# A change to a kernel

A Trainium2 kernel in Tile. Each change is traced through the code before it is run; then its result is given, and at the end why.

## The inputs

From the reference program:

~~~python
D_MODEL = 1024
BATCH = 1
SEQ = 1024
DEPTH = 1
N_MIXERS = 4
HEAD_DIM = 64
N_Q_HEADS = D_MODEL // HEAD_DIM
N_KV_HEADS = 4
GQA_GROUP = N_Q_HEADS // N_KV_HEADS
ATTN_Q_DIM = N_Q_HEADS * HEAD_DIM
ATTN_KV_DIM = N_KV_HEADS * HEAD_DIM
ATTN_IN_DIM = ATTN_Q_DIM + 2 * ATTN_KV_DIM
SWA_WINDOW = 128
SWA_BLOCK = 128
MOBA_BLOCK = 256
MOBA_TOP_K = 3
MOBA_Q_CHUNK = 64
GLA_HEADS = 4
GLA_KEY_DIM = D_MODEL // (2 * GLA_HEADS)
GLA_VAL_DIM = D_MODEL // GLA_HEADS
GLA_GATE_RANK = 16
GLA_GATE_TEMP = 16.0
GLA_IN_DIM = 2 * GLA_HEADS * GLA_KEY_DIM + 2 * GLA_HEADS * GLA_VAL_DIM + GLA_GATE_RANK
HGRN_EXPAND = 128
HGRN_HEADS = D_MODEL // HGRN_EXPAND
HGRN_KEY_DIM = HGRN_EXPAND
HGRN_VAL_DIM = D_MODEL // HGRN_HEADS
HGRN_IN_DIM = 4 * D_MODEL
LIN_CHUNK = 64
D_FF = ((8 * D_MODEL + 3 * 256 - 1) // (3 * 256)) * 256
RMS_EPS = 1e-6
kernel_name = 'hybrid_swa_moba_gla_hgrn2_trunk'
_drawn_inputs = setup_inputs
def setup_inputs(seed: int = 0) -> dict:
    key = jax.random.key(seed)
    ks = jax.random.split(key, 20)
    n_a, n_b, n_c, n_d = [(DEPTH - kind + N_MIXERS - 1) // N_MIXERS for kind in range(N_MIXERS)]
    def normal(k, shape):
        return jax.random.normal(k, shape, jnp.float32)
    def dense(k, shape, fan_in):
        return normal(k, shape) * (fan_in ** -0.5)
    def gain(k, shape):
        return 1.0 + 0.02 * normal(k, shape)
    return {
        'x': normal(ks[0], (BATCH, SEQ, D_MODEL)),
        'norm_mix': gain(ks[1], (DEPTH, D_MODEL)),
        'norm_ffn': gain(ks[2], (DEPTH, D_MODEL)),
        'swa_w_in': dense(ks[3], (n_a, D_MODEL, ATTN_IN_DIM), D_MODEL),
        'swa_sinks': 0.5 * normal(ks[4], (n_a, N_Q_HEADS)),
        'swa_w_out': dense(ks[5], (n_a, ATTN_Q_DIM, D_MODEL), ATTN_Q_DIM),
        'moba_w_in': dense(ks[6], (n_b, D_MODEL, ATTN_IN_DIM), D_MODEL),
        'moba_w_out': dense(ks[7], (n_b, ATTN_Q_DIM, D_MODEL), ATTN_Q_DIM),
        'gla_w_in': dense(ks[8], (n_c, D_MODEL, GLA_IN_DIM), D_MODEL),
        'gla_w_decay_up': dense(ks[9], (n_c, GLA_GATE_RANK, GLA_HEADS * GLA_KEY_DIM), GLA_GATE_RANK),
        'gla_b_decay': 0.1 * normal(ks[10], (n_c, GLA_HEADS * GLA_KEY_DIM)),
        'gla_out_norm': gain(ks[11], (n_c, GLA_VAL_DIM)),
        'gla_w_out': dense(ks[12], (n_c, GLA_HEADS * GLA_VAL_DIM, D_MODEL), GLA_HEADS * GLA_VAL_DIM),
        'hgrn_w_in': dense(ks[13], (n_d, D_MODEL, HGRN_IN_DIM), D_MODEL),
        'hgrn_lb_logits': 0.5 * normal(ks[14], (DEPTH, HGRN_HEADS * HGRN_KEY_DIM)),
        'hgrn_out_norm': gain(ks[15], (n_d, HGRN_VAL_DIM)),
        'hgrn_w_out': dense(ks[16], (n_d, HGRN_HEADS * HGRN_VAL_DIM, D_MODEL), HGRN_HEADS * HGRN_VAL_DIM),
        'ffn_w_gate_up': dense(ks[17], (DEPTH, D_MODEL, 2 * D_FF), D_MODEL),
        'ffn_w_down': dense(ks[18], (DEPTH, D_FF, D_MODEL), D_FF),
        'final_norm': gain(ks[19], (D_MODEL,)),
    }
def setup_inputs(seed=0):
    import zlib
    import numpy as np
    out = dict(_drawn_inputs(seed))
    spreads = {}
    factors = {'norm_mix': 5.393, 'norm_ffn': 3.905, 'final_norm': 22.731, 'swa_sinks': 33.859}
    for name, (base, spread) in spreads.items():
        noise = np.random.default_rng([zlib.crc32(name.encode()), seed]).standard_normal(out[name].shape)
        drawn = base * np.exp(spread * noise) if base else spread * noise
        out[name] = __import__('jax').numpy.asarray(drawn.astype(out[name].dtype))
    for name, factor in factors.items():
        out[name] = (out[name] * factor).astype(out[name].dtype)
    return out
~~~

## The kernel

This version passes the check below. Parts that the changes do not touch are left out, as marked.

~~~python
from contextlib import ExitStack
import numpy as np
import concourse.bass as bass
import concourse.tile as tile
from concourse import mybir
from concourse._compat import with_exitstack
from concourse.masks import make_identity
F32 = mybir.dt.float32
F32R = mybir.dt.float32r
AF = mybir.ActivationFunctionType
ALU = mybir.AluOpType
PSUM = bass.MemoryType.PSUM
DRAM = bass.MemoryType.DRAM
P = 128
T = 1024
D = 1024
NT = T // P
NK = D // P
HD = 64
NH = 16
NKV = 4
G = NH // NKV
FF = 2816
NF = FF // P
# ... lines 25 to 27 left out
def trunk_kernel(
# ... lines 29 to 37 left out
    w_dn: bass.AP,
    norm_fin: bass.AP,
    out: bass.AP,
):
# ... lines 42 to 46 left out
    w_dn = w_dn[0]
    out = out[0]
    def f(ap):
        return ap.bitcast(F32)
    def split(hi, lo, src, hi_eng, lo_eng):
        if hi_eng is nc.scalar:
            nc.scalar.activation(hi, src, AF.Copy)
        else:
            hi_eng.tensor_copy(hi, src)
        lo_eng.tensor_tensor(lo, src, f(hi), ALU.subtract)
    const = ctx.enter_context(tc.tile_pool(name="const", bufs=1))
    hpool = ctx.enter_context(tc.tile_pool(name="hpool", bufs=1))
    rows = ctx.enter_context(tc.tile_pool(name="rows", bufs=1, side="right", reuse_waits="tile"))
    wp = ctx.enter_context(tc.tile_pool(name="wp", bufs=3, side="right"))
    dram = ctx.enter_context(tc.tile_pool(name="scratch", bufs=1, space=DRAM))
    psg = ctx.enter_context(tc.tile_pool(name="psum_g", bufs=4, space=PSUM))
    psa = ctx.enter_context(tc.tile_pool(name="psum_a", bufs=4, space=PSUM))
    ident = const.tile([P, P], F32, name="ident")
    small = const.tile([P, 2 + 2 * NH + 8], F32, name="small")
    sink_bc, sink_neg = (small[:, 2 + i * NH : 2 + (i + 1) * NH] for i in range(2))
    qscale = small[:, 2 + 2 * NH :]
# ... lines 68 to 74 stand in the diff
        off = (n % 2) * P
        return HH[:, n // 2, :, p * G : (p + 1) * G, off : off + P]
    def row(name, tag):
        return rows.tile([P, D], F32, tag=tag, name=name, bufs={"xa": 4, "xb": 2, "wbc": 1}[tag])
    def stats(name):
        return rows.tile([P, 4], F32, tag="ssq", name=name, bufs=4)
    class Norm:
        def __init__(self, t, xt, w_row, key):
            self.t, self.xt, self.w_row, self.key = t, xt, w_row, key
        def scale(self, halves=False):
            key = f"{self.key}_{self.t}"
            self.xn = row(f"xn_{key}", "xb")
            ssq = stats(f"ssq_{key}")
            if halves:
                h = D // 2
                nc.scalar.activation(self.xn[:, :h], self.xt[:, :h], AF.Square, accum_out=ssq[:, 0:1])
                nc.vector.scalar_tensor_tensor(
                    self.xn[:, h:], self.xt[:, h:], 1.0, self.xt[:, h:], ALU.mult, ALU.mult, accum_out=ssq[:, 3:4]
                )
                nc.gpsimd.tensor_tensor(ssq[:, 0:1], ssq[:, 0:1], ssq[:, 3:4], ALU.add)
            else:
                nc.scalar.activation(self.xn, self.xt, AF.Square, accum_out=ssq[:, 0:1])
            nc.gpsimd.tensor_scalar(ssq[:, 1:2], ssq[:, 0:1], 1.0 / D, EPS, ALU.mult, ALU.add)
            nc.gpsimd.tensor_tensor(ssq[:, 2:3], ssq[:, 1:2], small[:, 0:1], ALU.pow)
            self.r = ssq[:, 2:3]
        def apply(self, parts=1):
            w = D // parts
            for i in range(parts):
                s = slice(i * w, i * w + w)
# ... lines 104 to 106 left out
        def transpose(self):
            self.pts = []
            for b in range(2):
                pt = psa.tile([P, 4, P], F32, tag="a", name=f"pt_{self.key}_{self.t}_{b}")
# ... lines 111 to 113 left out
                self.pts.append(pt)
        def store(self):
            slot, off = hslot(self.t)
            for b in range(2):
                hi = slot[:, 0, 4 * b : 4 * b + 4, off : off + P]
                lo = slot[:, 1, 4 * b : 4 * b + 4, off : off + P]
                split(hi, lo, self.pts[b], nc.scalar, nc.vector)
    class Weights:
        def __init__(self):
            self.jobs, self.nl, self.ns, self.lo = [], 0, 0, {}
            self.target, self.held = 0, False
        def add(self, key, shape, loader, lo_eng, alloc=None):
            alloc = alloc or (lambda shape, name: wp.tile(shape, F32R, tag="wc", name=name, bufs=3))
            self.jobs.append((key, shape, loader, lo_eng, alloc))
        def load(self, upto):
            while self.nl < min(upto, len(self.jobs)):
                key, shape, loader, _, _ = self.jobs[self.nl]
                raw = wp.tile([P] + shape, F32, tag="raw", name=f"raw_{key}", bufs=3)
                loader(raw)
                self.lo[self.nl] = raw
                self.nl += 1
        def split(self, upto):
            while self.ns < min(upto, len(self.jobs)):
                self.load(self.ns + 1)
                key, shape, _, lo_eng, alloc = self.jobs[self.ns]
                w = alloc([P, 2] + shape, f"wc_{key}")
                split(w[:, 0], w[:, 1], self.lo[self.ns], nc.scalar, lo_eng)
                self.lo[self.ns] = w
# ... lines 142 to 147 left out
        def get(self, i):
            self.split(i + 1)
            return self.lo[i]
    W = Weights()
    def cols(src, c0, cn=P):
        def go(raw):
            nc.sync.dma_start(raw, src[:, c0 : c0 + cn].rearrange("(k p) n -> p k n", p=P))
        return go
    def wo_rows(c, nh, raw):
        p, g = c // G, c % G
        for par in range(2):
            r0 = ((2 * p + par) * G + g) * HD
            nc.sync.dma_start(
                raw[par * HD : (par + 1) * HD],
                w_out[r0 : r0 + 2 * HD, nh * 512 : nh * 512 + 512].rearrange("(c d) n -> d c n", d=HD),
            )
    for half in range(2):
        for i in range(10):
            c0 = D + i * P if i < 2 else (i - 2) * P
            W.add(f"c{half}_{i}", [NK, P], cols(w_in, c0), nc.gpsimd)
    def add_wo(key, c, nh, eng, alloc=None):
        jobs[key, c // 2] = len(W.jobs)
        W.add(f"{key}_{nh}_{c}", [2, 512], lambda raw: wo_rows(c, nh, raw), eng, alloc)
    jobs = {}
    for nh in range(2):
        for c in range(0, 8, 2):
            add_wo(f"o0{nh}", c, nh, nc.gpsimd)
    for key, engs in (("oA", (nc.vector, nc.vector)), ("oB", (nc.vector, nc.gpsimd))):
        for c in range(0, 8, 2):
            for nh in range(2):
                add_wo(f"{key}{nh}", c, nh, engs[nh])
    class Stream:
        def __init__(self, gen):
            self.gen, self.late, self.done = gen, [], False
        def tick(self):
            ready = [e for e in self.late if e[0] <= 0]
            self.late = [[e[0] - 1, e[1]] for e in self.late if e[0] > 0]
            for e in ready:
                e[1]()
        def run(self, n):
            for _ in range(n):
                try:
                    delayed = next(self.gen)
                except StopIteration:
                    self.done = True
                    break
                if delayed:
                    self.late.append([6, delayed])
                self.tick()
        def finish(self):
            while not self.done:
# ... lines 199 to 202 left out
    def gemm_steps(ps, wc, half, ahead, delayed):
        hh = HH[:, 2 * half : 2 * half + 2]
        n = 0
        for k in range(NK):
            for wl, hl in ((0, 0), (0, 1), (1, 0)):
                nc.tensor.matmul(
                    ps, wc[:, wl, k], hh[:, :, hl, k, :], start=(n == 0), stop=(n == 3 * NK - 1)
# ... lines 210 to 214 left out
    vpool_cm = tc.tile_pool(name="vpool", bufs=1)
    vpool = vpool_cm.__enter__()
    VV = vpool.tile([P, NT, 2, 4, HD], F32R, name="VV")
    kpool_cm = tc.tile_pool(name="kpool", bufs=1, side="right")
    kpool = kpool_cm.__enter__()
    KH = kpool.tile([P, NKV, T], F32R, name="KH")
    KL = kpool.tile([P, NKV, T], F32R, name="KL")
    early_cm = tc.tile_pool(name="early", bufs=1)
    early = early_cm.__enter__()
    new_qst = [lambda name: early.tile([P, 2, 4, P], F32R, tag="qst", name=name, bufs=2)]
    def slope(h):
        return float(np.exp2(np.float32(-8.0 * (h + 1) / NH)))
    def qkv_steps(half):
        for i in range(10):
            ts_ = slice(half * 512, half * 512 + 512)
            j = half * 10 + i
            wc = W.get(j)
            ps = psg.tile([P, 512], F32, tag="g", name=f"pc_{half}_{i}")
            def evac(i=i, ps=ps, ts_=ts_):
                if i < 2:
                    for par in range(2):
                        r = slice(par * HD, par * HD + HD)
                        r2 = slice((1 - par) * HD, (1 - par) * HD + HD)
                        kv = 2 * i + par
                        nc.scalar.activation(KH[r, kv, ts_], ps[r], AF.Copy)
                        nc.vector.tensor_tensor(KL[r, kv, ts_], ps[r], f(KH[r, kv, ts_]), ALU.subtract)
# ... lines 241 to 243 left out
                kv, gp = (i - 2) // 2, (i - 2) % 2
                qst = new_qst[0](f"qst_{half}_{i}")
                pv = ps.rearrange("p (n q) -> p n q", n=4)
                qsc = qscale[:, i - 2 : i - 1]
                nc.scalar.activation(qst[:, 0], pv, AF.Copy, scale=qsc)
                nc.vector.scalar_tensor_tensor(qst[:, 1], pv, qsc, f(qst[:, 0]), ALU.mult, ALU.subtract)
                for gi in range(2):
                    src = f(qst[gi * HD : (gi + 1) * HD])
                    for hl in range(2):
                        row = hl if kv % 2 == 0 else 1 - hl
                        dst = q_dram[half][kv][row * HD : (row + 1) * HD, :, gp * 2 + gi]
                        nc.sync.dma_start(dst, src[:, hl])
            yield from gemm_steps(ps, wc, half, lambda j=j: W.want(j + 3), evac)
# ... lines 257 to 259 left out
    def load_x(t):
        xts[t] = row(f"x_{t}", "xa")
# ... lines 262 to 264 left out
    wv_raw = [wp.tile([P, 4, 256], F32, tag="raw", name=f"wv_raw_{i}", bufs=3) for i in range(2)]
# ... lines 266 to 292 left out
    def v_mm(t, part, order):
# ... lines 294 to 296 left out
        seq = [(0, hl, 4 * kh + k) for kh in range(2) for hl in range(2) for k in range(4)]
# ... lines 298 to 305 left out
        for par in range(2):
            nc.scalar.activation(vt[:, :, par, par, :], pv[:, :, par, :], AF.Copy)
        for par in range(2):
# ... lines 309 to 371 left out
    class Unit:
# ... lines 373 to 386 left out
        def scores(self):
            n, kv, b0, key = self.n, self.kv, self.b0, self.key
# ... lines 389 to 391 left out
            self.tt = att.tile([P, G, 2 * P], F32, tag="t", name=f"t_{key}", bufs=3)
            self.st = att.tile([P, 6, G], F32, tag="st", name=f"st_{key}", bufs=4)
            st = self.st
            for gp in range(2):
                ps = psa.tile([P, 2, 2 * P], F32, tag="a", name=f"s_{key}_{gp}")
# ... lines 397 to 407 left out
        def exps(self):
            st, b0 = self.st, self.b0
# ... lines 410 to 417 left out
        def normalise(self):
            st, b0 = self.st, self.b0
# ... lines 420 to 437 left out
        def values(self):
            self.po = psa.tile([P, G, P], F32, tag="a", name=f"po_{self.key}")
            cnt = 0
            for pr, blk in self.prs:
                for hl in range(2):
                    nc.tensor.matmul(
                        self.po,
                        VV[:, blk, self.p].rearrange("p (a b) d -> p a b d", a=2)[:, self.par],
# ... lines 446 to 450 left out
        def store_hi(self):
            slot = o_slot(self.n, self.p)
            nc.scalar.activation(slot[self.rows, 0], self.po[self.rows], AF.Copy)
        def store_lo(self):
            slot = o_slot(self.n, self.p)
            rows, orow = self.rows, self.orow
            nc.vector.tensor_tensor(slot[rows, 1], self.po[rows], f(slot[rows, 0]), ALU.subtract)
            nc.vector.tensor_tensor(slot[rows, 1], f(slot[rows, 1]), self.po[orow], ALU.add)
# ... lines 459 to 461 left out
    while not s0.done:
# ... lines 463 to 467 left out
    class Queue:
        def __init__(self):
            self.now, self.at = 0, []
        def put(self, when, step):
            self.at.append((self.now + when, len(self.at), step))
        def tick(self):
            self.now += 1
            ready = [e for e in self.at if e[0] <= self.now]
            self.at = [e for e in self.at if e[0] > self.now]
            for e in sorted(ready, key=lambda e: e[:2]):
                e[2]()
        def flush(self):
            while self.at:
                self.tick()
    def v4(ap):
        return ap.rearrange("p (k n) -> p k n", k=4)
# ... lines 484 to 488 left out
    def add_x(t, nh, ps):
        s = slice(nh * 512, nh * 512 + 512)
        nc.vector.tensor_tensor(xr[t][:, s], ps, xr[t][:, s], ALU.add)
    def square(t, nh, ps):
        s = slice(nh * 512, nh * 512 + 512)
        nc.scalar.activation(ps if t > 5 else junk, xr[t][:, s], AF.Square, accum_out=st2[t][:, nh : nh + 1])
    def store_x2(t, *halves):
        for nh in halves:
            s = slice(nh * 512, nh * 512 + 512)
            nc.sync.dma_start(x2_dram[t][:, s], xr[t][:, s])
    def rstd(t):
        st = st2[t]
        nc.gpsimd.tensor_scalar(st[:, 2:3], st[:, 0:1], 1.0 / D, EPS, ALU.mult, ALU.add)
        nc.gpsimd.tensor_scalar(st[:, 3:4], st[:, 1:2], 1.0 / D, st[:, 2:3], ALU.mult, ALU.add)
        nc.gpsimd.tensor_tensor(st[:, 2:3], st[:, 3:4], small[:, 0:1], ALU.pow)
# ... lines 504 to 507 left out
    def n_block(j, b):
        lo, up = slice(0, 512), slice(512, 1024)
        rows_, s = {"al": (0, lo), "au": (0, up), "bu": (1, up), 1: (0, lo), 3: (1, lo), 2: (1, up), 4: (0, up)}[b]
        src = t2_rows(j) if b == 2 else xn[2 * j + rows_][:, s]
        n = slice(j * P, j * P + P)
        a_, b_ = slice(0, P), slice(P, 2 * P)
        dst = {
            "al": lambda: HH[:, j, :, :4, a_], "au": lambda: HH[:, j, :, 4:, a_], "bu": lambda: HH[:, j, :, 4:, b_],
            3: lambda: HH[:, j, :, :4, b_], 1: lambda: HT[5][:, :, :, n], 2: lambda: HT[6][:, :, :, n],
            4: lambda: HT[4][:, :, :, n],
        }[b]()
        pt = psa.tile([P, 4, P], F32, tag="a", name=f"pt_b_{j}_{b}")
        for i in range(4):
            nc.tensor.transpose(pt[:, i, :], src[:, i * P : (i + 1) * P], ident)
        nc.scalar.activation(dst[:, 0], pt, AF.Copy)
        lows[j, b] = dst, pt
    lows = {}
    def n_low(j, b):
        dst, pt = lows.pop((j, b))
        nc.vector.tensor_tensor(dst[:, 1], pt, f(dst[:, 0]), ALU.subtract)
# ... lines 528 to 532 left out
    def n_sum(j, b, eng):
        xa, xb = xn[2 * j], xn[2 * j + 1]
        al, au, bl, bu, t2 = xa[:, :512], xa[:, 512:], xb[:, :512], xb[:, 512:], t2_rows(j)
        dst, p, q = {1: (al, bl, al), 3: (bl, bu, bl), 2: (t2, bu, al), 4: (au, au, t2)}[b]
        eng.tensor_tensor(dst, p, q, ALU.subtract)
    extra = {}
    def att_iter(i, stream, per):
# ... lines 540 to 544 left out
        def more(k):
            for fn in extra.get((i, k), ()):
# ... lines 547 to 552 left out
        more(0)
# ... lines 554 to 564 left out
        more(1)
# ... lines 566 to 570 left out
        more(2)
# ... lines 572 to 579 left out
    def wo_step_mm(pss, wt, half, c, nh, ci):
        p, g = c // G, c % G
        n = 0
        for i in range(4):
            o = o_slot(4 * half + i, p)
# ... lines 585 to 590 left out
    def out0_steps():
        for nh in range(2):
            pss = [psg.tile([P, 512], F32, tag="g", name=f"mo_0_{nh}_{i}") for i in range(4)]
            for c2 in range(4):
                j = 20 + nh * 4 + c2
                wt = W.get(j)
                for ci in range(2):
                    c = 2 * c2 + ci
                    for n in wo_step_mm(pss, wt, 0, c, nh, ci):
# ... lines 600 to 604 left out
                        if c == 7 and n % 3 == 0:
                            add_x(t, nh, pss[t])
                            yield lambda t=t, nh=nh, ps=pss[t]: square(t, nh, ps)
                        else:
                            yield None
        pss = [psg.tile([P, 512], F32, tag="g", name=f"mo_1_{i}") for i in range(4)]
        for c2 in range(4):
            for nh in range(2):
                j = 28 + c2 * 2 + nh
                wt = W.get(j)
                for ci in range(2):
                    c = 2 * c2 + ci
                    for i in range(2):
                        o = o_slot(4 + i, c // G)
                        ps = pss[2 * i + nh]
                        for n, (a, b) in enumerate(((0, 0), (0, 1), (1, 0))):
                            nc.tensor.matmul(
                                ps, o[:, a, c % G], wt[:, b, ci],
# ... lines 623 to 626 left out
                            if c == 7 and n == 2:
                                add_x(4 + i, nh, ps)
                                yield lambda i=i, nh=nh, ps=ps: square(4 + i, nh, ps)
                            else:
                                yield None
    raw_jobs, raws = [], {}
    class Raw:
        n = 0
        @staticmethod
        def load(upto):
            while Raw.n < min(upto, len(raw_jobs)):
                key, go = raw_jobs[Raw.n]
                raws[key] = gp.tile([P, 1024], F32, tag="raw", name="raw_" + "_".join(map(str, key)), bufs=5)
                go(raws[key])
                Raw.n += 1
        @staticmethod
        def done(key):
            raws.pop(key)
            Raw.freed += 1
            Raw.load(Raw.freed + 5)
        freed = 0
    def add_raw_gu(g, kh):
        c0 = (g % 2) * FF + (g // 2) * 2 * P
        def go(raw):
# ... lines 651 to 667 stand in the diff
        extra.setdefault((i, k), []).extend(fns)
    def load_wbc():
        nonlocal wbc
        wbc = row("wbc_ffn", "wbc")
        nc.sync.dma_start(wbc, norm_ffn[0].partition_broadcast(P))
    def swap_gp():
        nonlocal gp
        kpool_cm.__exit__(None, None, None)
        gp = ctx.enter_context(tc.tile_pool(name="gp", bufs=1, side="right", reuse_waits="tile"))
    gp = None
    ev(17, 0, load_wbc)
    for t in range(4):
        ev(24, 2, lambda t=t: store_x2(t, 0))
        ev(29, 2, lambda t=t: store_x2(t, 1))
    ev(30, 0, lambda: rstd(0), lambda: rstd(1))
    ev(30, 1, lambda: apply(0))
# ... lines 684 to 691 left out
    ev(33, 1, lambda: n_both(1, "au"), lambda: Raw.load(1))
    ev(33, 2, lambda: n_both(1, "bu"))
    for b in (1, 3, 2, 4):
        eng = nc.vector if b < 3 else nc.gpsimd
        ev(33, 1, lambda b=b, eng=eng: n_sum(0, b, eng))
        ev(34, 1, lambda b=b, eng=eng: n_sum(1, b, eng))
    ev(34, 1, lambda: Raw.load(2))
# ... lines 699 to 703 left out
    ht_cm = tc.tile_pool(name="ht", bufs=1, reuse_waits="tile")
    ht = ht_cm.__enter__()
    HT = {i: ht.tile([P, 2, 4, 512], F32R, name=f"HT{i}") for i in (6, 5, 4)}
    def moving(i, hl, k, j0, j1):
        if i in HT:
            return v4(HT[i][:, hl, k])[:, j0:j1]
        par, k0 = {1: (0, 0), 2: (0, 4), 3: (1, 4), 7: (1, 0)}[i]
        return HH[:, j0:j1, hl, k0 + k, par * P : par * P + P]
# ... lines 712 to 714 left out
    def new_ws(name):
        nonlocal ws_made, ws_pair
        m = ws_made % 9
        ws_made += 1
        if m < 3:
            return wp.tile([P, 2, 4, P], F32R, tag="raw", name=f"ws_{name}", bufs=3)
        if m % 2:
            ws_pair = wp.tile([P, 2, 2, 4, P], F32R, tag="wc", name=f"ws2_{name}", bufs=3)
            return ws_pair[:, 0]
        return ws_pair[:, 1]
    def ws_free(a):
        m = a % 9
        last = a - 9 if m < 3 or m % 2 == 0 else a - 8
        if last >= 0:
            return seq[last] in done
        return W.ns >= W_LAST - 2 + a if a < 3 else ob_done >= W_LAST - 2 + (a - 3) // 2
    order = (1, 6, 5, 7, 2, 4, 3)
    seq = [(0, 6), (0, 1), (0, 5), (0, 4), (1, 1), (1, 5), (0, 2), (0, 7), (0, 3)]
    seq += [(1, i) for i in (6, 2, 7, 4, 3)]
    head = [("h", *seq[i]) for i in range(6)] + [("l", *seq[i]) for i in range(4)]
    head += [("g", 0, 2), ("g", 0, 7), ("l", 1, 1), ("l", 1, 5), ("g", 0, 3)]
    head += [("g", 1, i) for i in (6, 2, 7, 4, 3)]
    for g in range(2, NG):
        seq += [(g, i) for i in order]
        head += [("g", g, i) for i in order]
    ws, sums, done = {}, {}, set()
    def new_sum(g, i):
        sums[g, i] = gp.tile([P, 4, P], F32, tag="sum", name=f"sum_{g}_{i}", bufs=4)
        return sums[g, i]
    def prep(item):
        steps = []
        g, i = item
        name = f"{g}_{i}"
        lk, hk = ("g", g, 0), ("g", g, 1)
        def blk(r, j):
            return v4(raws[lk if r == 0 else hk])[:, :, j * P : j * P + P]
        def tt(i, a, b, op):
            def go():
                x, y = a(), b()
                nc.gpsimd.tensor_tensor(new_sum(g, i), x, y, op)
            made.add((g, i))
            steps.append(go)
        if i in (5, 6) and (g, 1) not in made:
            tt(1, lambda: blk(0, 1), lambda: blk(1, 1), ALU.add)
        if i == 6:
            tt(2, lambda: sums[g, 1], lambda: blk(0, 0), ALU.subtract)
        elif i == 7:
            tt(3, lambda: blk(0, 0), lambda: blk(0, 1), ALU.subtract)
        elif i == 3:
            tt(4, lambda: blk(1, 0), lambda: sums[g, 2], ALU.subtract)
        src = {
# ... lines 766 to 768 left out
        def hi():
            ws[item] = w = new_ws(name)
            nc.scalar.activation(w[:, 0], src(), AF.Copy)
        def lo():
            w = ws[item]
            nc.vector.tensor_tensor(w[:, 1], src(), f(w[:, 0]), ALU.subtract)
            if i == 7:
                Raw.done(lk)
            if i == 3:
                Raw.done(hk)
        return steps + [hi, lo]
    made = set()
    nprep = 0
    def prep_more(n, spread):
        nonlocal nprep
        while n and nprep < len(seq) and ws_free(nprep):
            steps = prep(seq[nprep])
            for i, st in enumerate(steps):
                Q.put(1 + i * spread // len(steps), st)
            nprep += 1
            n -= 1
    Q = Queue()
    banks, p1s, us, gates, ups = {}, {}, {}, {}, {}
    def act_tile(g, f_):
        kp, u = g // 2, g % 2
        store = ups if u else gates
        if (kp, f_) not in store:
            store[kp, f_] = row(f"{'up' if u else 'gate'}_{kp}_{f_}", "xb" if u else "xa")
        return store[kp, f_]
    def finish(g, f_, half, ps=None):
        kp, u = g // 2, g % 2
        s = slice(half * 512, half * 512 + 512)
        gate = gates[kp, f_] if u else act_tile(g, f_)
        if u == 0:
            nc.scalar.activation(gate[:, s], gate[:, s] if ps is None else ps, AF.Silu)
            return
        if ps is None:
            nc.gpsimd.tensor_tensor(gate[:, s], gate[:, s], ups[kp, f_][:, s], ALU.mult)
# ... lines 807 to 815 stand in the diff
            nc.scalar.activation(p1s[g], banks[g, "A"], AF.Copy)
        def u(n):
            if n == 0:
                us[g] = row(f"u_{g}", "wbc")
            nc.vector.tensor_tensor(us[g][:, n * 512 : n * 512 + 512], banks[g, "B"], p1s[g], ALU.add)
        def c(bank, n, f_, half):
            dst = act_tile(g, f_)[:, half * 512 : half * 512 + 512]
            nc.vector.tensor_tensor(dst, banks[g, bank], us[g][:, n * 512 : n * 512 + 512], ALU.add)
        if i == 1:
            Q.put(4, p1)
            if g == 0:
                Q.put(6, lambda: u(0))
        elif i == 6:
            if g:
                Q.put(4, lambda: u(0))
        elif i == 7:
            Q.put(4, lambda: u(1))
            Q.put(8, lambda: c("C", 1, 1, 1))
            Q.put(12, lambda: finish(g, 1, 1))
            if g == 0:
                Q.put(13, lambda: c("D", 1, 1, 0))
                Q.put(16, lambda: finish(g, 1, 0))
        elif i == 2:
            Q.put(6, lambda: finish(g, 0, 0, banks[g, "A"]))
        elif i == 4:
            if g:
                Q.put(4, lambda: c("D", 1, 1, 0))
                Q.put(8, lambda: finish(g, 1, 0))
        elif i == 3:
            Q.put(4, lambda: c("C", 0, 0, 1))
            Q.put(8, lambda: finish(g, 0, 1))
    BANK = {1: ("A", psg, "g"), 2: ("A", psg, "g"), 6: ("B", psa, "a"), 7: ("B", psa, "a"),
            5: ("C", psg, "g"), 3: ("C", psg, "g"), 4: ("D", psa, "a")}
    def product(part, g, i):
        letter, pool, tag = BANK[i]
        first = i not in (2, 7, 3)
        if first and part != "l":
            banks[g, letter] = pool.tile([P, 512], F32, tag=tag, name=f"gu_{g}_{letter}")
        ps, w = banks[g, letter], ws[g, i]
        j0, j1 = {"g": (0, 4), "h": (0, 3), "l": (3, 4)}[part]
        n = 0
        for k in range(4):
            for wl, hl in ((0, 0), (0, 1), (1, 0)):
                nc.tensor.matmul(
                    v4(ps)[:, j0:j1], w[:, wl, k], moving(i, hl, k, j0, j1),
                    start=(first and part != "l" and n == 0), stop=(n == 11), skip_group_check=True,
                )
                n += 1
                Q.tick()
    opss = [psg.tile([P, 512], F32, tag="g", name=f"mo_2_{i}") for i in range(4)]
    def o_mm(i, c, nh, wt):
        o = o_slot(6 + i, c // G)
        for n, (a, b) in enumerate(((0, 0), (0, 1), (1, 0))):
# ... lines 869 to 872 left out
            Q.tick()
    def o_products():
        nonlocal ob_done
        for c2 in range(3):
            for nh in range(2):
                j = 36 + 2 * c2 + nh
                wt = W.get(j)
# ... lines 880 to 886 left out
        wts = [W.get(42), W.get(43)]
# ... lines 888 to 893 left out
    def at(when, fn, *a):
        Q.put(when, lambda: fn(*a))
# ... lines 896 to 906 left out
    at(24, Raw.load, 3)
    at(44, Raw.load, 4)
    at(64, Raw.load, 5)
# ... lines 910 to 913 left out
    for i, nh, w in ((0, 0, 80), (0, 1, 86), (1, 0, 92), (1, 1, 98)):
        at(w, add_x, 6 + i, nh, opss[2 * i + nh])
        at(w + 2, square, 6 + i, nh, opss[2 * i + nh])
    at(89, rstd, 6)
    at(101, rstd, 7)
    at(100, store_x2, 6, 0, 1)
    at(110, store_x2, 7, 0, 1)
    at(99, apply, 6)
    at(106, apply, 7)
    at(108, n_both, 3, "al")
    at(111, n_both, 3, "au")
    at(119, n_sum, 3, 1, nc.vector)
    at(120, n_block, 3, "bu")
    at(121, n_sum, 3, 3, nc.gpsimd)
    at(121, n_sum, 3, 2, nc.vector)
    at(122, n_low, 3, "bu")
# ... lines 930 to 961 stand in the diff
            prep_more(2, 11)
        product(*item)
# ... lines 964 to 981 stand in the diff
            fin[t] = stats(f"ssq_f_{t}"), row(f"sq_{t}", "xb")
        st, y = fin[t]
        a = acc[t]
        if t < NT - 1:
            if nh == 1:
                nc.scalar.activation(y, a, AF.Square, accum_out=st[:, 0:1])
                nc.gpsimd.tensor_scalar(st[:, 3:4], st[:, 0:1], 1.0 / D, EPS, ALU.mult, ALU.add)
                nc.gpsimd.tensor_tensor(st[:, 2:3], st[:, 3:4], small[:, 0:1], ALU.pow)
                if t > 0:
                    final_store(t - 1)
            return
        s = slice(nh * 512, nh * 512 + 512)
        nc.scalar.activation(row(f"junk_{nh}", "xa")[:, :512], a[:, s], AF.Square, accum_out=st[:, nh : nh + 1])
        if nh == 0:
            nc.gpsimd.tensor_scalar(st[:, 2:3], st[:, 0:1], 1.0 / D, EPS, ALU.mult, ALU.add)
            final_store(t - 1)
        nc.vector.tensor_tensor(y[:, s], a[:, s], wbc[:, s], ALU.mult)
        if nh == 0:
            return
        nc.gpsimd.tensor_scalar(st[:, 3:4], st[:, 1:2], 1.0 / D, st[:, 2:3], ALU.mult, ALU.add)
        nc.gpsimd.tensor_tensor(st[:, 2:3], st[:, 3:4], small[:, 0:1], ALU.pow)
        nc.vector.tensor_scalar(y[:, :512], y[:, :512], st[:, 2:3], None, ALU.mult)
        nc.sync.dma_start(out[t * P : (t + 1) * P, :512], y[:, :512])
        nc.scalar.activation(y[:, 512:], y[:, 512:], AF.Copy, scale=st[:, 2:3])
        nc.scalar.dma_start(out[t * P : (t + 1) * P, 512:], y[:, 512:])
    def final_store(t):
# ... lines 1008 to 1046 stand in the diff
    "x", "norm_mix", "norm_ffn", "swa_w_in", "swa_sinks", "swa_w_out", "ffn_w_gate_up", "ffn_w_down", "final_norm",
]
_OUTS = [((1, 1024, 1024), "float32")]
def kernel(**inputs):
    import numpy as _np
    import concourse.bacc as _bacc
    import concourse.tile as _tile
    from concourse import mybir as _mybir
    from concourse.bass_utils import run_bass_kernel_spmd as _run
    nc = _bacc.Bacc("TRN2", target_bir_lowering=False, num_devices=1)
    arrays, args = {}, []
    for name in _INS:
        a = _np.ascontiguousarray(inputs[name])
        arrays[f"in_{name}_dram"] = a
        args.append(nc.dram_tensor(f"in_{name}_dram", a.shape, _mybir.dt.from_np(a.dtype), kind="ExternalInput").ap())
    for i, (shape, dtype) in enumerate(_OUTS):
        dt = _mybir.dt.from_np(_np.dtype(dtype))
        args.append(nc.dram_tensor(f"out_{i}_dram", shape, dt, kind="ExternalOutput").ap())
# ... lines 1065 to 1068 left out
~~~

## The check

Each version is built for the chip and then run in the instruction-level simulator with its race detector on. The run must end, and the outputs must be finite and agree with the reference within bounds. A version can fail by a data race, a semaphore race, a deadlock, NaN or inf, wrong values, a read of memory that it has not written, or a refusal by the build. The simulator fills memory that was never written with NaN and refuses most reads of bytes that still belong to an earlier tile. Tile gives a tile its slot at its first write; tiles of one tag take their slots in the order in which the code first writes them, while other ready work may be reordered; a deadlock over slots is found when the kernel is built.

## Change 1, to the kernel above

~~~diff
--- before.py
+++ after.py
@@ -68,7 +68,10 @@
     HH = hpool.tile([P, 4, 2, NK, 2 * P], F32R, name="HH")
     q_dram = [[dram.tile([P, 4, G, P], F32, name=f"qs_{i}_{kv}") for kv in range(NKV)] for i in range(2)]
     x2_dram = [dram.tile([P, D], F32, name=f"x2s_{t}") for t in range(NT)]
-    act_dram = [dram.tile([P, T], F32, name=f"act_{c}") for c in range(NF)]
+    DROUNDS = (2, 2, 2, 3)
+    NPAIR = sum(DROUNDS)
+    actp_dram = [[dram.tile([P, T], F32, name=f"actp_{p}_{b}") for b in range(4)] for p in range(NPAIR)]
+    act_dram = {c: dram.tile([P, T], F32, name=f"act_{c}") for c in range(2 * NPAIR, NF)}
     def hslot(t):
         return HH[:, t // 2], (t % 2) * P
     def o_slot(n, p):
@@ -651,17 +654,21 @@
             src = w_gu[kh * 512 : kh * 512 + 512, c0 : c0 + 2 * P]
             nc.sync.dma_start(raw.rearrange("p (k n) -> p k n", k=4), src.rearrange("(k p) n -> p k n", p=P))
         raw_jobs.append((("g", g, kh), go))
-    def add_raw_act(c):
-        raw_jobs.append((("a", c), lambda raw: nc.sync.dma_start(raw, act_dram[c])))
-    def add_raw_dn(c):
-        raw_jobs.append((("d", c), lambda raw: nc.sync.dma_start(raw, w_dn[c * P : (c + 1) * P, :])))
+    def add_raw_act(key, src, n=T):
+        raw_jobs.append((key, lambda raw: nc.sync.dma_start(raw[:, :n], src[:, :n])))
     NG = NF
     for g in range(NG):
         add_raw_gu(g, 0)
         add_raw_gu(g, 1)
-    for c in range(NF):
-        add_raw_act(c)
-        add_raw_dn(c)
+    drounds = []
+    for n in DROUNDS:
+        at_ = drounds[-1][-1] + 1 if drounds else 0
+        drounds.append(range(at_, at_ + n))
+        for b in range(4):
+            for p in drounds[-1]:
+                add_raw_act(("s", p, b), actp_dram[p][b], 512 if b == 3 else T)
+    for c in act_dram:
+        add_raw_act(("a", c), act_dram[c])
     s2 = Stream(out0_steps())
     wbc = None
     def ev(i, k, *fns):
@@ -807,9 +814,30 @@
         else:
             nc.vector.tensor_tensor(gate[:, s], gate[:, s], ps, ALU.mult)
         acts[kp, f_] = acts.get((kp, f_), 0) + 1
-        if acts[kp, f_] == 2:
-            nc.sync.dma_start(act_dram[2 * kp + f_], gate)
+        if kp >= NPAIR:
+            if acts[kp, f_] == 2:
+                nc.sync.dma_start(act_dram[2 * kp + f_], gate)
+        elif acts[kp, f_] == 2 and acts.get((kp, 1 - f_), 0) == 2:
+            act_sums(kp)
     acts = {}
+    def act_sums(kp):
+        a, b = slice(0, 512), slice(512, 1024)
+        g0, g1, u0, u1 = gates[kp, 0], gates[kp, 1], ups[kp, 0], ups[kp, 1]
+        for i, (dst, x_, y_, op) in enumerate((
+            (u1[:, a], g0[:, b], g1[:, b], ALU.add),
+            (u0[:, b], g0[:, a], g0[:, b], ALU.subtract),
+            (u0[:, a], u1[:, a], g0[:, a], ALU.subtract),
+            (u1[:, b], g1[:, a], u0[:, a], ALU.subtract),
+        )):
+            Q.put(2 + 5 * i, lambda dst=dst, x_=x_, y_=y_, op=op: nc.gpsimd.tensor_tensor(dst, x_, y_, op))
+        def store():
+            rows_ = actp_dram[kp]
+            nc.sync.dma_start(rows_[0][:, a], g0[:, a])
+            nc.sync.dma_start(rows_[0][:, b], g1[:, a])
+            nc.sync.dma_start(rows_[3][:, a], g1[:, b])
+            nc.sync.dma_start(rows_[1], u0)
+            nc.sync.dma_start(rows_[2], u1)
+        Q.put(30, store)
     def after(g, i):
         def p1():
             p1s[g] = gp.tile([P, 512], F32, tag="p1", name=f"p1_{g}", bufs=1)
@@ -930,32 +958,111 @@
     at(123, n_sum, 3, 4, nc.vector)
     for b, w in ((1, 126), (2, 131), (3, 136), (4, 141)):
         at(w, n_both, 3, b)
-    slots = {}
-    def h_slot(par, k0):
-        return [HH[:, j, :, k0 : k0 + 4, par * P : par * P + P] for j in range(4)]
-    slots[1], slots[2], slots[4], slots[5] = h_slot(0, 0), h_slot(0, 4), h_slot(1, 0), h_slot(1, 4)
-    def d_steps(c, j):
-        key = ("a" if j < 2 else "d", c)
-        def src():
-            return v4(raws[key][:, (j % 2) * 512 : (j % 2) * 512 + 512])
+    slots = [HH[:, j, :, k0 : k0 + 4, par * P : par * P + P] for par, k0 in ((0, 0), (1, 0), (0, 4), (1, 4)) for j in range(4)]
+    DORDER = (1, 2, 6, 7, 5, 3, 4)
+    LAST4 = list(act_dram)
+    dops, d_slot, d_left = [], {}, {}
+    for ps_ in drounds:
+        for i in DORDER:
+            for p in ps_:
+                dops += [("s", i, p), ("w", i, p)]
+    for c in LAST4:
+        dops += [("c", c, 0), ("c", c, 2)]
+    dops += [("c", c, 3) for c in LAST4] + [("c", c, 1) for c in LAST4]
+    for o, op in enumerate(dops):
+        d_slot[op] = slots[o % 16]
+    d_done, ndop = set(), 0
+    w_raw, w_closed, w_next, w_pair = {}, set(), 0, None
+    G_OPS = len(seq)
+    def w_free(a):
+        m = a % 9
+        olds = (a - 9,) if m < 3 else (a - 9, a - 8) if m % 2 else ()
+        return all(seq[o] in done if o < G_OPS else o - G_OPS in w_closed for o in olds)
+    def w_more():
+        nonlocal w_next, w_pair
+        while w_next < NF and w_free(G_OPS + w_next):
+            c, m = w_next, (G_OPS + w_next) % 9
+            if m < 3:
+                raw = wp.tile([P, 1024], F32, tag="raw", name=f"wd_{c}", bufs=3)
+            elif m % 2:
+                w_pair = wp.tile([P, 2, 1024], F32, tag="wc", name=f"wd2_{c}", bufs=3)
+                raw = w_pair[:, 0]
+            else:
+                raw = w_pair[:, 1]
+            nc.sync.dma_start(raw, w_dn[c * P : (c + 1) * P, :])
+            w_raw[c] = raw
+            w_next += 1
+    t2_raw = {}
+    def d_steps(op):
+        kind, i, p = op
+        dst = d_slot[op]
+        steps, eng, end = [], nc.vector, None
+        if kind == "c":
+            half = slice((p % 2) * 512, (p % 2) * 512 + 512)
+            if p < 2:
+                key = ("a", i)
+                if key not in raws:
+                    return None
+                src = lambda: raws[key][:, half]
+                end = (lambda: Raw.done(key)) if p == 1 else None
+            else:
+                if i not in w_raw:
+                    return None
+                src = lambda: w_raw[i][:, half]
+                end = (lambda: w_closed.add(i)) if p == 3 else None
+        elif kind == "s":
+            b, h = {1: (0, 0), 2: (0, 1), 6: (1, 0), 7: (1, 1), 5: (2, 0), 3: (2, 1), 4: (3, 0)}[i]
+            key = ("s", p, b)
+            if key not in raws:
+                return None
+            src = lambda: raws[key][:, h * 512 : h * 512 + 512]
+            end = (lambda: Raw.done(key)) if h or b == 3 else None
+            eng = nc.gpsimd
+        else:
+            c0, c1 = 2 * p, 2 * p + 1
+            if c0 not in w_raw or c1 not in w_raw:
+                return None
+            b11, b12 = w_raw[c0][:, :512], w_raw[c0][:, 512:]
+            b21, b22 = w_raw[c1][:, :512], w_raw[c1][:, 512:]
+            def tt(dst, x_, y_):
+                return lambda: nc.gpsimd.tensor_tensor(dst, x_, y_, ALU.subtract)
+            def t2():
+                t2_raw[p] = gp.tile([P, 512], F32, tag="sum", name=f"t2_{p}", bufs=4)
+                nc.gpsimd.tensor_tensor(t2_raw[p], b22, b11, ALU.subtract)
+            if i == 6:
+                steps = [tt(b11, b12, b11), t2]
+            elif i == 7:
+                steps = [tt(b12, b22, b12)]
+            elif i == 4:
+                steps = [lambda: tt(b21, b21, t2_raw[p])()]
+            src = {
+                1: lambda: b11, 2: lambda: b21, 6: lambda: t2_raw[p], 7: lambda: b12, 5: lambda: b11,
+                3: lambda: b22, 4: lambda: b21,
+            }[i]
+            end = {5: lambda: w_closed.add(c0), 4: lambda: w_closed.add(c1)}.get(i)
         def hi():
-            if c in (0, 3):
-                slots.setdefault(c % 7, []).append(new_ws(f"d_{c}_{j}"))
-            nc.scalar.activation(slots[c % 7][j][:, 0], src(), AF.Copy)
+            nc.scalar.activation(dst[:, 0], v4(src()), AF.Copy)
         def lo():
-            w = slots[c % 7][j]
-            nc.vector.tensor_tensor(w[:, 1], src(), f(w[:, 0]), ALU.subtract)
-            if j % 2:
-                Raw.done(key)
-        return [hi, lo]
-    D_FIRST = {
-        6: ((0, 0),), 5: ((0, 1), (1, 0)), 4: ((0, 2), (1, 1)), 3: ((0, 3), (1, 2)), 2: ((1, 3), (2, 0)),
-        1: ((2, 1), (2, 2)), 0: ((2, 3),),
-    }
-    def d_prep(left):
-        for c, j in D_FIRST[left]:
-            for i, st in enumerate(d_steps(c, j)):
-                Q.put(1 + 3 * i, st)
+            eng.tensor_tensor(dst[:, 1], v4(src()), f(dst[:, 0]), ALU.subtract)
+            if end:
+                end()
+                w_more()
+        return steps + [hi, lo]
+    def d_more(n, spread):
+        nonlocal ndop
+        todo = []
+        while n and ndop < len(dops):
+            o = ndop
+            free = (NG - 1, (1, 7, 2, 3)[o // 4]) in done if o < 16 else dops[o - 16][1:] in d_done
+            steps = d_steps(dops[o]) if free else None
+            if steps is None:
+                break
+            todo.append(steps)
+            ndop += 1
+            n -= 1
+        total = sum(len(st) for st in todo)
+        for k, st in enumerate(st for steps in todo for st in steps):
+            Q.put(1 + k * spread // total, st)
     o_products()
     for n, item in enumerate(head):
         if Q.now >= 96 + 48:
@@ -964,18 +1071,51 @@
         if item[0] != "h":
             done.add(item[1:])
             after(*item[1:])
-        left = len(head) - 1 - n
-        if left < 7:
-            d_prep(left)
+        if len(head) - 1 - n < 7:
+            w_more()
+            d_more(2, 10)
     Q.flush()
     ht_cm.__exit__(None, None, None)
     accp = ctx.enter_context(tc.tile_pool(name="accp", bufs=1, reuse_waits="tile"))
     acc = [accp.tile([P, D], F32, name=f"acc_{t}") for t in range(NT)]
-    slots[6] = [accp.tile([P, 2, 4, P], F32R, name=f"dx_{i}") for i in range(4)]
+    y1 = [accp.tile([P, 512], F32, name=f"y1_{j}") for j in range(4)]
+    y7 = [accp.tile([P, 512], F32, name=f"y7_{j}") for j in range(4)]
     wbc = row("wbc_fin", "wbc")
-    for t in range(NT):
+    for t in (0, 2, 4, 6, 1, 3, 5, 7):
         nc.sync.dma_start(acc[t], x2_dram[t])
     nc.sync.dma_start(wbc, norm_fin.partition_broadcast(P))
+    def d_out(i, j):
+        a, b = slice(0, 512), slice(512, 1024)
+        return {
+            1: y1[j], 2: acc[2 * j][:, a], 6: acc[2 * j][:, b], 7: y7[j], 5: acc[2 * j + 1][:, b],
+            3: acc[2 * j][:, b], 4: acc[2 * j + 1][:, a],
+        }[i]
+    dbanks = {}
+    def d_product(r, i):
+        ps_ = drounds[r]
+        first = i in (1, 6, 5, 4)
+        bank = "X" if i in (1, 2, 5, 3) else "Y"
+        for j in range(4):
+            if first:
+                pool, tag = (psg, "g") if bank == "X" else (psa, "a")
+                dbanks[bank, j] = pool.tile([P, 512], F32, tag=tag, name=f"d_{r}_{i}_{j}")
+            ps = dbanks[bank, j]
+            n = 0
+            for p in ps_:
+                a_, d_ = d_slot["s", i, p], d_slot["w", i, p]
+                for a, b in ((0, 0), (0, 1), (1, 0)):
+                    nc.tensor.matmul(
+                        v4(ps), a_[:, a, j], d_[:, b], start=(first and n == 0), stop=(n == 3 * len(ps_) - 1),
+                        skip_group_check=True,
+                    )
+                    n += 1
+                    Q.tick()
+            def out_(ps=ps, dst=d_out(i, j)):
+                if r == 0 and i in (1, 7):
+                    nc.scalar.activation(dst, ps, AF.Copy)
+                else:
+                    nc.vector.tensor_tensor(dst, ps, dst, ALU.add)
+            Q.put(3, out_)
     fin = {}
     def final_norm(t, nh):
         if nh == 0:
@@ -1008,39 +1148,48 @@
         nc.vector.tensor_tensor(acc[t], acc[t], wbc, ALU.mult)
         nc.scalar.activation(acc[t], acc[t], AF.Copy, scale=fin[t][0][:, 2:3])
         nc.sync.dma_start(out[t * P : (t + 1) * P, :], acc[t])
-    ROUNDS = (3, 3, 4, 3, 3, 3, 3)
-    c0 = 0
-    for r, size in enumerate(ROUNDS):
-        cs = range(c0, c0 + size)
-        c0 += size
-        if r + 1 < len(ROUNDS):
-            more = [st for c in range(c0, c0 + ROUNDS[r + 1]) for j in range(4) for st in d_steps(c, j)]
-            for i, st in enumerate(more):
-                Q.put(1 + i * (48 * size - 8) // len(more), st)
-        for t in range(NT):
-            for nh in range(2):
-                pool, tag = (psg, "g") if nh else (psa, "a")
-                ps = pool.tile([P, 512], F32, tag=tag, name=f"d_{r}_{t}_{nh}")
-                s = slice(nh * 512, nh * 512 + 512)
-                n = 0
-                for c in cs:
-                    sl = slots[c % 7]
-                    a_, d_ = sl[t % 2], sl[2 + nh]
-                    for a, b in ((0, 0), (0, 1), (1, 0)):
-                        nc.tensor.matmul(
-                            v4(ps), a_[:, a, t // 2], d_[:, b],
-                            start=(n == 0), stop=(n == 3 * size - 1),
-                        )
-                        n += 1
-                        Q.tick()
-                def add(r=r, t=t, nh=nh, s=s, ps=ps):
-                    nc.vector.tensor_tensor(acc[t][:, s], ps, acc[t][:, s], ALU.add)
-                    if r == len(ROUNDS) - 1:
-                        final_norm(t, nh)
-                if t == NT - 1 and r == len(ROUNDS) - 1:
-                    add()
-                else:
-                    Q.put(4, add)
+    for r, ps_ in enumerate(drounds):
+        for i in DORDER:
+            w_more()
+            d_more(2 * len(ps_) + 1, 12 * len(ps_) - 3)
+            d_product(r, i)
+            for p in ps_:
+                d_done.add((i, p))
+    def y_sums(j):
+        a, b = slice(0, 512), slice(512, 1024)
+        lo, up = acc[2 * j], acc[2 * j + 1]
+        return [
+            lambda dst=dst, x_=x_: nc.gpsimd.tensor_tensor(dst, dst, x_, ALU.add)
+            for dst, x_ in ((lo[:, b], y1[j]), (y7[j], y1[j]), (up[:, a], y7[j]), (up[:, b], y7[j]))
+        ]
+    for j in range(4):
+        for k, st in enumerate(y_sums(j)):
+            Q.put(6 + 22 * j + 5 * k, st)
+    while ndop < len(dops):
+        w_more()
+        before = ndop
+        d_more(16, 4)
+        Q.tick()
+        assert ndop > before
+    for t in range(NT):
+        for nh in range(2):
+            pool, tag = (psg, "g") if nh else (psa, "a")
+            ps = pool.tile([P, 512], F32, tag=tag, name=f"dl_{t}_{nh}")
+            s = slice(nh * 512, nh * 512 + 512)
+            n = 0
+            for c in LAST4:
+                a_, d_ = d_slot["c", c, t % 2], d_slot["c", c, 2 + nh]
+                for a, b in ((0, 0), (0, 1), (1, 0)):
+                    nc.tensor.matmul(v4(ps), a_[:, a, t // 2], d_[:, b], start=(n == 0), stop=(n == 11))
+                    n += 1
+                    Q.tick()
+            def add(t=t, nh=nh, s=s, ps=ps):
+                nc.vector.tensor_tensor(acc[t][:, s], ps, acc[t][:, s], ALU.add)
+                final_norm(t, nh)
+            if t == NT - 1:
+                add()
+            else:
+                Q.put(4, add)
     Q.flush()
     manual.__exit__(None, None, None)
 _INS = [
~~~

### Trace

1. The hunks in order.
 - Hunk 1: `actp_dram` holds 9 pairs × 4 DRAM rows, and `act_dram` becomes a dict for c = 18..21.
 - Hunk 2: raw jobs become 36 `("s", p, b)` loads, then 4 `("a", c)` loads, in `gp` tag `raw` (5 buffers).
 - Hunk 3: `finish` calls `act_sums` when kp < 9. It writes `ups` (tag `xb`, 2 buffers), reads `gates` (tag `xa`, 4 buffers) and stores.
 - Hunk 4: 16 HH slots, the `dops` list, `w_more` (`wp` tags `raw` and `wc`), `d_steps` (`t2` in tag `sum`) and `d_more`.
 - Hunk 5: the last seven head items call `w_more` and `d_more(2, 10)`. `y1` and `y7` replace `dx`. `d_product` uses psg (X) and psa (Y).
 - Hunk 6: four rounds of seven products, `y_sums`, a drain loop, then direct products for `LAST4`.

2. Algebra of the left side. Half 0 holds even token tiles and half 1 odd ones, as the removed code read `sl[t % 2]` at `t // 2`. So A11=g0a, A12=g1a, A21=g0b, A22=g1b. `act_sums` gives u1a=A21+A22=S1, u0b=A11−A21=S3, u0a=S1−A11=S2, u1b=A12−S2=S4. The stores are row 0=(A11,A12), row 1=(S2,S3), row 2=(S1,S4), and row 3's first half=A22. The map `{1:(0,0),2:(0,1),6:(1,0),7:(1,1),5:(2,0),3:(2,1),4:(3,0)}` matches. Row 3's unwritten half is never read, because job b=3 has n=512 and op 4 reads h=0.

3. Right side and outputs. Op 6 turns b11 into T1=B12−B11 and makes T2=B22−T1. Op 7 turns b12 into T3=B22−B12. Op 4 turns b21 into B21−T2. Ops 1 and 2 take b11 and b21 earlier. Bank X holds P1, read to y1, then P1+P2, which is C11. Bank Y holds P6 into C12, then P6+P7 into y7. X then holds P5 into C22, and P5+P3 into C12. Y holds the negated P4 into C21. `y_sums` adds y1 to C12 and to y7, then y7 to C21 and C22. That is Winograd's scheme with the right signs.

4. Are `y1` and `y7` read before a write? At r=0, products 1 and 7 copy into them, so the first access writes all 512 columns. Other targets are `acc`, loaded from `x2_dram`.

5. PSUM. Product 2 accumulates with start=False on a bank whose first matmul in product 1 had start=True over all 512 columns. The Trainium skill's PSUM page says a matmul without `first_mm` adds where the bit is set, and allows a synchronised mid-group read. Does product 2 overwrite bank X,3 before y1 gets it? `Q.put(3, out_)` for j=3 fires at tick 3 of the next product's j=0, and X,3 is touched only after three more column tiles. The drain is emitted first, and Tile orders the pair. Four X and four Y tiles fill the two pools' 4 buffers. Each new one follows its slot's drain.

6. `act_sums` lifetimes. For odd g, the final `finish` comes 8 ticks after product 3, so sums run 10, 15, 20 and 25 ticks into the next group and the store at 38. The next `ups` are written a group later (84 ticks each), and gates have 4 buffers for two pairs. The trigger fires once, since f_=1 finishes before f_=0. All multiplications by `ups` were emitted earlier. Closed.

7. Weight tiles. `len(seq)` = 14+140 = 154, and 154 % 9 = 1. w0 follows seq 145 (20,4), and w1 follows 146 (20,3). w2/w3 share a pair after 147,148; w4/w5 after 149,150; w6/w7 after 151,152; w8 after 153. Could w0 be written before ws 153 in tag `raw`? `ws_free(153)` needs seq 144, so its `hi` is emitted during item 145, before w0. w9 needs c0 closed, w10 c1, w11 c2 and c3, w13 c4 and c5, w15 c6 and c7, w17 c8, w18 c9, w19 c10, w20 c11 and c12. Closing occurs in the final `lo` on that tile: op 5 for c0 of a pair and op 4 for c1. No later reader exists.

8. Is every operand emitted before its product? Head: after (21,1) ops 0,1; after 6 ops 2,3; after 5 none (slot 4 waits on 7); after 7 ops 4,5; after 2 ops 6,7; after 4 ops 8,9; after 3 ops 10,11. The slot order (0,0),(1,0),(0,4),(1,4) agrees with `(1, 7, 2, 3)` and `moving`. `Q.flush()` emits them all.
 Round 0, i=1: ops 12–15, then op 16 waits on (1,0). i=2: 16–19. i=6: 20–23. i=7: 24–27. i=5: 28–31. Each product uses ops 12 behind, so all are present. Raw window: (s,1,2) is job 5 and two rows were freed by op 2, so 7 are loaded; (s,1,3) is job 7 and needs 3, freed by op 7. Good.

9. Middle to last. Round 2 i=5 takes 84–87; i=3 takes 88–91 (op 89 needs w16 and w17, open after c8 closed at op 73); i=4 takes 92–95. Round 3, three pairs: i=1 takes 96–99 and uses 84–89; i=2 takes 100–105 and uses 90–95; i=6 takes 106–111 and uses 96–101; i=7 takes 112–117 and uses 102–107; i=5 takes 118–123 and uses 108–113; i=3 takes 124–129 and uses 114–119; i=4 takes 130–136 minus the blocked last, so ndop=136, and uses 120–125. The `a` rows: (a,21) is job 39 and needs 35 freed; ops 120 and 122 give 35. w20 and w21 follow c12, closed at op 109.

10. Can `assert ndop > before` fail? Ops 136–141 need dops 120–125 done, which holds, and all four `a` rows stay until p==1. One call takes all six; the loop ends. The first direct product uses (c,0) and (c,2), all emitted by then; (c,3) is used 12 ticks later and the spread is 4. Closed.

11. Step order inside the queue. Ties sort by list length at put, which could invert steps across calls. Each round's spread 12·len−3 ends inside the 12·len ticks of its product, and the head's 10 inside 12, so calls do not overlap.

12. `y_sums` against `final_norm`: pair j ends at tick 21+22j, while its even tile's second half is added after 48j+24 ticks. Sums come first for j=0 (21 against 24) and for j=3 (87 against 168).

13. Legality and space. GpSimd touches only SBUF tiles. PSUM is read by VectorE or ScalarE, with one PSUM input each. `y1`+`y7` is 8×2 KiB = 16 KiB, equal to the removed `dx` of 4×4 KiB. `sum` holds at most 3 live `t2` in 4 buffers, because the next round's op 6 follows the last op 4. The `wc` pair [P,2,1024] has the size of the old [P,2,2,4,P]. New DRAM rows are stored long before their loads: pair 8 stores in group 18, and `s` loads start near group 20.

14. Weighing. No fault was found. The extra Winograd additions cost some precision, though the three-term hi/lo products keep that small. The riskiest access is the reuse of HH slots and weight tiles, closed by `dops[o - 16][1:] in d_done` and by `w_closed` in `w_free`. The forecast is a pass; what remains is a tolerance or a scheduling limit not visible in the code.

Verdict before the run: it passes the check (chance of passing: 82 in 100).

### Result

The version passed the check. It also gave the right result on a Trainium2 chip.

## Why change 1 passed

A near version produced NaN or inf:

~~~text
NonfiniteError: actp_0_3_97 has 65536 nan elements, 50%
~~~

From that version to this one:

~~~diff
--- before.py
+++ after.py
@@ -655,6 +655,6 @@
             nc.sync.dma_start(raw.rearrange("p (k n) -> p k n", k=4), src.rearrange("(k p) n -> p k n", p=P))
         raw_jobs.append((("g", g, kh), go))
-    def add_raw_act(key, src):
-        raw_jobs.append((key, lambda raw: nc.sync.dma_start(raw, src)))
+    def add_raw_act(key, src, n=T):
+        raw_jobs.append((key, lambda raw: nc.sync.dma_start(raw[:, :n], src[:, :n])))
     NG = NF
     for g in range(NG):
@@ -667,5 +667,5 @@
         for b in range(4):
             for p in drounds[-1]:
-                add_raw_act(("s", p, b), actp_dram[p][b])
+                add_raw_act(("s", p, b), actp_dram[p][b], 512 if b == 3 else T)
     for c in act_dram:
         add_raw_act(("a", c), act_dram[c])
~~~

`act_sums` fills only half of each pair's fourth row: `nc.sync.dma_start(rows_[3][:, a], g1[:, b])`, with `a` the first 512 columns. Rows 0, 1 and 2 are written over all 1024. The fourth row is `[P, T]`, and no printed line writes its upper 512 columns. `add_raw_act(("s", p, b), actp_dram[p][b], 512 if b == 3 else T)`, with `raw[:, :n]` and `src[:, :n]`, keeps the load to the written half. Its consumer, operand 4 at `(3, 0)`, reads only `raws[key][:, 0:512]`.

The near version loaded the whole row. Its message names `actp_0_3`, pair 0 row 3, with 65536 NaN elements: 128 × 512 of 128 × 1024, exactly the unwritten half. The arithmetic would not have used those columns, yet the load itself was refused. The rule comes from the check and the message: memory never written holds NaN, and moving it counts even if no product uses it.

The other risk, reuse of the HH slots and weight tiles, is held by `dops[o - 16][1:] in d_done` and by `w_closed` in `w_free`.

The trace in hindsight. The forecast was right. Step 2 decided the narrow place: "job b=3 has n=512 and op 4 reads h=0" is the very difference from the near version. One timing in it is off, without harm: step 13 has the `s` loads start "near group 20", but `Raw.load(Raw.freed + 5)` reaches the first of them at 40 freed rows, with the `lo` of (19,3), which `ws_free` lets out in group 18; pair 0 was stored in group 2. Recounted and agreeing: 154 weight slots before `w_next`, 142 entries in `dops`, ops 73 and 109 as the closings of c8 and c12, 35 rows freed before row 39, and 16 KiB for `y1` and `y7`. Step 7's moment for the `hi` of item 153 also agrees: `ws_free(153)` opens at item 145. The run settles step 14's doubts about tolerance and scheduling; the chip result was also right.

To carry over. When a change packs results into scratch rows and leaves part of one unwritten, compare each load's column range with the stores to that row, even where no later operand reads the extra columns.
